# A change to a kernel

A Trainium2 kernel in Tile for eight cores. Each change is traced through the code before it is run; then its result is given, and at the end why.

## The inputs

From the reference program:

~~~python
D_MODEL = 2048
BATCH = 1
SEQ = 512
DEPTH = 1
CHUNK = 64
N_MIXERS = 2
N_RWKV = (DEPTH + N_MIXERS - 1) // N_MIXERS
N_MAMBA = DEPTH // N_MIXERS
RWKV_HEAD = 64
RWKV_HEADS = D_MODEL // RWKV_HEAD
LORA_DECAY = 96
LORA_ICLR = 96
LORA_VALUE = 64
LORA_GATE = 256
GN_EPS = 64e-5
SSM_INNER = 2 * D_MODEL
SSM_HEAD = 64
SSM_HEADS = SSM_INNER // SSM_HEAD
SSM_GROUPS = 8
SSM_HPG = SSM_HEADS // SSM_GROUPS
SSM_STATE = 128
SSM_CONV = 4
SSM_BC = SSM_GROUPS * SSM_STATE
SSM_CONV_DIM = SSM_INNER + 2 * SSM_BC
SSM_PROJ = SSM_INNER + SSM_CONV_DIM + SSM_HEADS
FFN_HIDDEN = 5504
FFN_CONV = 3
RMS_EPS = 1e-6
N_MOD = 6
kernel_name = "rwkv7_mamba2_convffn_sandwich_adaln_trunk"
~~~

The reference program's inputs, by name, type and shape, before any split over the cores:

~~~text
x: bfloat16 [1, 512, 2048]
c: bfloat16 [1, 2048]
ada_w: bfloat16 [2048, 12288]
ada_b: bfloat16 [12288]
ada_table: bfloat16 [1, 12288]
norm_mix_pre: bfloat16 [1, 2048]
norm_mix_post: bfloat16 [1, 2048]
norm_ffn_pre: bfloat16 [1, 2048]
norm_ffn_post: bfloat16 [1, 2048]
rwkv_mu: bfloat16 [1, 6, 2048]
rwkv_w_rkv: bfloat16 [1, 3, 2048, 2048]
rwkv_w0: bfloat16 [1, 2048]
rwkv_w1: bfloat16 [1, 2048, 96]
rwkv_w2: bfloat16 [1, 96, 2048]
rwkv_a0: bfloat16 [1, 2048]
rwkv_a1: bfloat16 [1, 2048, 96]
rwkv_a2: bfloat16 [1, 96, 2048]
rwkv_v0: bfloat16 [0, 2048]
rwkv_v1: bfloat16 [0, 2048, 64]
rwkv_v2: bfloat16 [0, 64, 2048]
rwkv_g1: bfloat16 [1, 2048, 256]
rwkv_g2: bfloat16 [1, 256, 2048]
rwkv_k_k: bfloat16 [1, 2048]
rwkv_k_a: bfloat16 [1, 2048]
rwkv_r_k: bfloat16 [1, 32, 64]
rwkv_ln_w: bfloat16 [1, 2048]
rwkv_ln_b: bfloat16 [1, 2048]
rwkv_w_o: bfloat16 [1, 2048, 2048]
ssm_w_in: bfloat16 [0, 2048, 10304]
ssm_conv_w: bfloat16 [0, 4, 6144]
ssm_conv_b: bfloat16 [0, 6144]
ssm_dt_bias: bfloat16 [0, 64]
ssm_a_log: bfloat16 [0, 64]
ssm_d: bfloat16 [0, 64]
ssm_norm: bfloat16 [0, 4096]
ssm_w_out: bfloat16 [0, 4096, 2048]
ffn_w_in: bfloat16 [1, 2048, 11008]
ffn_conv_w: bfloat16 [1, 3, 11008]
ffn_conv_b: bfloat16 [1, 11008]
ffn_w_out: bfloat16 [1, 5504, 2048]
~~~

## The kernel

This version passes the check below. Parts that the changes do not touch are left out, as marked.

~~~python
from contextlib import ExitStack
import ml_dtypes
import numpy as np
import concourse.bass as bass
from concourse import mybir
F = mybir.dt.float32
BF = mybir.dt.bfloat16
A = mybir.AluOpType
ACT = mybir.ActivationFunctionType
GROUPS = [list(range(8))]
ALL = ("core_a", "core_b", "hbm")
D = 2048
T = 512
EXPM05 = 0.6065306597126334
PSUM = bass.MemoryType.PSUM
def input_shard_spec():
    c2 = (None, ALL)
    return {
        "norm_mix_pre": c2,
        "norm_mix_post": c2,
        "norm_ffn_pre": c2,
        "norm_ffn_post": c2,
# ... lines 23 to 62 left out
def kernel(tc, ins, outs):
    nc = tc.nc
    V, S, G, PE = nc.vector, nc.scalar, nc.gpsimd, nc.tensor
# ... lines 66 to 72 left out
    def pool(name, bufs=1, space=None, stack=root, side="left"):
        if space is None:
            return stack.enter_context(tc.tile_pool(name=name, bufs=bufs, side=side))
        return stack.enter_context(tc.tile_pool(name=name, bufs=bufs, space=space, side=side))
    with root:
        cp = pool("cst")
        cb = cp.tile([128, cb_np.shape[1]], BF, name="cb")
        cf = cp.tile([128, cf_np.shape[1]], F, name="cf")
# ... lines 81 to 91 left out
        seg = cp.tile([128, T], BF, name="seg")
        G.memset(seg[:], 1.0)
        G.memset(seg[:, 0::32], 0.0)
        sel = cp.tile([8, 128], BF, name="sel")
        xr = cp.tile([128, 4, 256], BF, name="xr")
        frow = cp.tile([48, 128], BF, name="frow")
        st2 = cp.tile([128, 32], F, name="st2")
        crow = cp.tile([16, 128], BF, name="crow")
        nc.sync.dma_start(out=crow[:], in_=ins["c"].rearrange("o (k p) -> (o k) p", p=128))
        b20 = cp.tile([128, 4], F, name="b20")
# ... lines 102 to 106 left out
        th = cp.tile([16, 128], F, name="th")
# ... lines 108 to 114 left out
        xs = [xp.tile([128, D], BF, name=f"x{tb}") for tb in range(4)]
        csl = xp.tile([16, 128], BF, name="csl")
        adab = xp.tile([1, 2, 256], BF, name="adab")
        adat = xp.tile([1, 2, 256], BF, name="adat")
        nrow = xp.tile([1, 256], BF, name="nrow")
        badd = xp.tile([1, 2, 256], F, name="badd")
        mrow = xp.tile([1, 2, 256], F, name="mrow")
        srow = xp.tile([1, 2, 256], F, name="srow")
        grow = xp.tile([8, 512], F, name="grow")
        st = xp.tile([128, 8], F, name="st")
        ada1 = xp.tile([128, 16, 2, 256], BF, name="ada1")
# ... lines 126 to 138 left out
        for tb in range(4):
            nc.sync.dma_start(out=xs[tb][:], in_=ins["x"][0, tb * 128 : (tb + 1) * 128, :])
        vrow = cp.tile([128, 128], BF, name="vrow")
# ... lines 142 to 144 left out
        lw = hp_.tile([128, 16, 128], BF, name="lw")
        G.memset(lw[:], 0.0)
        hT = hp_.tile([128, 16, 520], BF, name="hT")
        xx = hp_.tile([128, 16, T], BF, name="xx")
# ... lines 149 to 152 left out
        w_rkv = hp_.tile([128, 3, 16, 256], BF, name="w_rkv")
        wv = ins["rwkv_w_rkv"][0].rearrange("j (k p) n -> j p k n", p=128)
        w2 = hp_.tile([96, 256], BF, name="w2")
        a2 = hp_.tile([96, 256], BF, name="a2")
        g2 = hp_.tile([128, 2, 256], BF, name="g2")
# ... lines 158 to 165 left out
        pst = ps_a.tile([128, 256], BF, name="pst")
        PE.transpose(pst[:, 0:16], csl[:], ident[0:16, 0:16])
        cT = cp.tile([128, 48], BF, name="cT")
        G.memset(cT[:, 16:48], 0.0)
        V.tensor_copy(cT[:, 0:16], pst[:, 0:16])
        pst2 = ps_a.tile([128, 256], BF, name="pst2")
        vT = cp.tile([128, 128], F, name="vT")
# ... lines 173 to 175 left out
        g1ps = ps_a.tile([1, 512], F, name="g1ps")
# ... lines 177 to 182 left out
        with tc.collective(replica_groups=GROUPS, shared_outs=[grow[:]], sems=1) as cc:
            inc = cc.remote_dma_broadcast_einops(
                grow[:], srow[:].rearrange("p j c -> p (j c)"), remote_sem=cc.sems[0], repeat="R p f -> S (R p) f")
            cc.wait_inc(cc.sems[0], inc, acquire=[grow[:]])
        G.tensor_copy(lw[0:1, 0, 0:56], grow[0:1, 0:56])
        G.tensor_copy(w_rkv[0:1, :, 0:16:8, 0:1], grow[0:1, 0:6].rearrange("p (a b c) -> p a b c", a=3, b=2))
# ... lines 189 to 200 left out
        for tb in range(4):
# ... lines 202 to 212 left out
        gps = ps_a.tile([128, 2, 2, 8], F, name="pst")
# ... lines 214 to 217 left out
        g1T = cp.tile([128, 2, 16], F, name="g1T")
        V.tensor_copy(g1T[:].rearrange("p j (r h) -> p j h r", h=2), gps[:])
        plo = ps_l.tile([128, T], F, name="pl")
        lsd = hp_.tile([64, T], BF, name="lsd")
        lab = hp_.tile([128, 520], BF, name="lab")
        G.memset(lab[:, 0:8], 0.0)
        def lora1(k):
            PE.matmul(plo[:], lhsT=lw[:, k, :], rhs=hT[:, k, 8:520], start=(k == 0), stop=(k == 15))
        for off, m, w in ((44, 3, 12), (32, 4, 12), (0, 5, 32)):
            V.tensor_tensor(lw[:, :, 64 + off : 64 + off + w], lw[:, :, off : off + w], muT[:, m, :].unsqueeze(2).broadcast_to([128, 16, w]), op=A.mult)
        for k in range(16):
            pt = ps_t.tile([128, T], BF, name="pt")
# ... lines 230 to 243 left out
        omka = cp.tile([128, 2], F, name="omka")
# ... lines 245 to 252 left out
        ms.enter_context(tc.manual_schedule(engines={mybir.EngineType.PE, mybir.EngineType.Activation, mybir.EngineType.DVE, mybir.EngineType.Pool}))
        S.activation(lab[:, 8:264], plo[:, 0:256], ACT.Copy)
        V.tensor_copy(lab[:, 264:520], plo[:, 256:512])
        ld = pp.tile([128, 2, T], F, name="ld", tag="ld")
        aT = pp.tile([128, 2, T], BF, name="aT")
        gT = pp.tile([128, 2, T], BF, name="gT")
        rT = pp.tile([128, 2, T], BF, name="rT")
        kT = pp.tile([128, 2, T], BF, name="kT")
        vvT = pp.tile([128, 2, T], BF, name="vvT")
        rh = pp.tile([128, 2, T], BF, name="rh")
# ... lines 263 to 267 left out
        zz = elp.tile([128, 8, D], BF, name="zz")
# ... lines 269 to 271 left out
        adab2 = elp.tile([1, 4, 256], BF, name="adab2")
        adat2 = elp.tile([1, 4, 256], BF, name="adat2")
        nrow2 = elp.tile([1, 3, 256], BF, name="nrow2")
        scs1 = ExitStack()
        sp1 = pool("scan1", stack=scs1, side="right")
        arz = sp1.tile([128, 2, 2, 4, 2, 128], BF, name="arz")
        def big(name, dt=BF, p_=None):
            return (p_ or sp1).tile([128, 2, T], dt, name=name)
        kk0, sq = big("kk0"), big("sq")
        rn = sp1.tile([128, 2, T], F, name="rn", tag="rn")
        rnb = big("rnb")
        cs = big("cs", F)
        e1s = sp1.tile([128, 2, 16, 34], BF, name="e1s")
# ... lines 285 to 288 left out
        pw0 = sp1.tile([128, 16, 2, 64], BF, name="pw0")
        def ch(t):
            return t.rearrange("p (n i) -> p n i", i=32)
        pre, done = {}, set()
        def premix(j, m):
            pre[j, m] = mq.tile([128, 2, T], BF, name=f"q{j}{m}")
            for i in range(2):
                k = 2 * m + i
                S.activation(pre[j, m][:, i, :], xx[:, k, :], ACT.Copy, scale=muT[:, j, k : k + 1])
                done.add((j, k))
        t1s = {}
        def mix(j, m):
            t1 = pre.pop((j, m), None) or mp.tile([128, 2, T], BF, name="t1")
            for i in range(2):
                k = 2 * m + i
                if (j == 1 and i and m > 1) or (j == 2 and m > 4):
                    S.activation(t1[:, i, :], xx[:, k, :], ACT.Copy, scale=muT[:, j, k : k + 1])
                elif (j, k) not in done:
                    V.tensor_scalar(t1[:, i, :], xx[:, k, :], muT[:, j, k : k + 1], None, op0=A.mult)
            pool_ = m in (((), (5,), (1, 3))[j] if j else (1, 3, 5, 7))
            (G if pool_ else V).tensor_tensor(t1[:], t1[:], hT[:, 2 * m : 2 * m + 2, 8:520], op=A.add)
            t1s[j, 2 * m], t1s[j, 2 * m + 1] = t1[:, 0, :], t1[:, 1, :]
        mixes = [(j, m) for j in (1, 0, 2) for m in range(8)]
        def ahead(n):
            while n > 0 and mixes:
                mix(*mixes.pop(0))
                n -= 1
        def project(j, dst, side=()):
            pr_ = [ps_r.tile([128, T], F, name=f"prk{c}") for c in range(2)]
            for k in range(16):
                for c in range(2):
                    PE.matmul(pr_[c][:], lhsT=w_rkv[:, j, k, c * 128 : (c + 1) * 128], rhs=t1s[j, k], start=(k == 0), stop=(k == 15))
                if k % 2:
                    ahead(1)
                for f in side[k : k + 1]:
                    f()
            for c in range(2):
                S.activation(dst[:, c, :], pr_[c][:], ACT.Copy)
# ... lines 327 to 340 left out
        def low_w(c):
            pz = ps_l.tile([128, T], F, name="pl")
            PE.matmul(pz[:], lhsT=w2[:, c * 128 : (c + 1) * 128], rhs=lgw[:], start=True, stop=True)
            S.activation(ld[:, c, :], pz[:], ACT.Sigmoid, bias=w0T[:, c : c + 1])
        def low_a(c):
            pz = ps_k.tile([128, T], F, name="pk")
            PE.matmul(pz[:], lhsT=a2[:, c * 128 : (c + 1) * 128], rhs=lga[:], start=True, stop=True)
            S.activation(aT[:, c, :], pz[:], ACT.Sigmoid, bias=a0T[:, c : c + 1])
        def low_g(c):
            cs_ = slice(c * 128, (c + 1) * 128)
            pz = ps_l.tile([128, T], F, name="pl")
            PE.matmul(pz[:], lhsT=g2[:, 0, cs_], rhs=lgg[:, 0, :], start=True, stop=False)
            PE.matmul(pz[:], lhsT=g2[:, 1, cs_], rhs=lgg[:, 1, :], start=False, stop=True)
            S.activation(gT[:, c, :], pz[:], ACT.Copy)
        def s_kk0():
            for c in range(2):
                V.tensor_scalar(kk0[:, c, :], kT[:, c, :], kkT[:, c : c + 1], None, op0=A.mult)
            S.activation(sq[:], kk0[:], ACT.Square)
        def s_norm():
            for c in range(2):
                pss = ps_k.tile([128, T], F, name="pk")
                PE.matmul(pss[:], lhsT=ones_bd, rhs=sq[:, c, :], start=True, stop=True)
                V.tensor_scalar(rn[:, c, :], pss[:], 1e-24, None, op0=A.max)
        def s_ln():
            S.activation(rnb[:], rn[:], ACT.Abs_reciprocal_sqrt)
        def s_cs(c):
            V.tensor_tensor_scan(cs[:, c, :], seg[:], ld[:, c, :], 0.0, op0=A.mult, op1=A.add)
        def s_exp(c):
            S.activation(e1[:, c], ch(cs[:, c, :]), ACT.Exp, scale=-EXPM05)
            S.activation(e2[:, c, :], cs[:, c, :], ACT.Exp, scale=EXPM05)
        def s_k2():
            for c in range(2):
                V.tensor_scalar(k2[:, c, :], aT[:, c, :], kaT[:, c : c + 1], omka[:, c : c + 1], op0=A.mult, op1=A.add)
            V.tensor_tensor(k2[:], k2[:], kT[:], op=A.mult)
        def s_kkn(c):
            V.tensor_tensor(kkn[:, c, :], kk0[:, c, :], rnb[:, c, :], op=A.mult)
            V.tensor_tensor(ch(ah[:, c, :]), ch(kkn[:, c, :]), e3[:, c], op=A.mult)
        def s_bh(c):
            V.tensor_tensor(bh[:, c, :], kkn[:, c, :], aT[:, c, :], op=A.mult)
            V.tensor_tensor(bh[:, c, :], bh[:, c, :], e2[:, c, :], op=A.mult)
        def s_arz(c):
            for par in range(2):
                z = slice(64 * par, 64 * par + 64)
                V.tensor_copy(arz[z, par, c, :, 0, :], ah[z, c, :].rearrange("p (t i) -> p t i", i=128))
        def s_pw(f, hf):
            pn = (ps_k if f else ps_l).tile([128, 8, 64], F, name="pk" if f else "pl")
            for g in range(8 * hf, 8 * hf + 8):
                tb, c, par = g // 4, g % 4 // 2, g % 2
                for b in range(2):
                    rs = slice(64 * b, 64 * b + 64)
                    a_, b_ = arz[:, par, c, tb, 0, rs], bh[:, c, 128 * tb + 64 * b : 128 * tb + 64 * b + 64]
                    PE.matmul(pn[rs, g - 8 * hf, :], lhsT=(a_, b_)[f], rhs=(b_, a_)[f], start=True, stop=True, skip_group_check=True)
            V.tensor_tensor(pw0[:, 8 * hf : 8 * hf + 8, f, :], pn[:], low_bd[:, 64 * f : 64 * f + 64].unsqueeze(1).broadcast_to([128, 8, 64]), op=A.mult)
        def s_rh(c):
            G.tensor_tensor(ch(rh[:, c, :]), ch(rT[:, c, :]), e1[:, c], op=A.mult)
        def s_arh(c):
            for par in range(2):
                z = slice(64 * par, 64 * par + 64)
                S.activation(arz[z, par, c, :, 1, :], rh[z, c, :].rearrange("p (t i) -> p t i", i=128), ACT.Copy)
        def seq(*fs):
            def run():
                for f in fs:
                    f()
            return run
        def L(f, *a):
            return lambda: f(*a)
        none = seq()
        ahead(1)
        plc = ps_l.tile([64, T], F, name="pl")
# ... lines 410 to 415 left out
        lgw = hp_.tile([96, T], BF, name="lgw")
        lga = hp_.tile([96, T], BF, name="lga")
        lgg = hp_.tile([128, 2, T], BF, name="lgg")
        with tc.collective(replica_groups=GROUPS, shared_outs=[lgw[:], lga[:], lgg[:]], sems=3) as cc:
            inc = cc.remote_dma_broadcast_einops(lgw[:], lsd[44:56, :], remote_sem=cc.sems[0], repeat="R i t -> S (R i) t")
            cc.wait_inc(cc.sems[0], inc, acquire=[lgw[:]])
            inc = cc.remote_dma_broadcast_einops(lga[:], lsd[32:44, :], remote_sem=cc.sems[1], repeat="R i t -> S (R i) t")
            cc.wait_inc(cc.sems[1], inc, acquire=[lga[:]])
            inc = cc.remote_dma_broadcast_einops(lgg[:], lsd[0:32, :], remote_sem=cc.sems[2], repeat="R (h i) t -> S (R i) h t", sizes={"h": 2})
            cc.wait_inc(cc.sems[2], inc, acquire=[lgg[:]])
        ahead(2)
        project(1, kT, [none] * 7 + [L(premix, 0, 1), none, L(premix, 0, 3), none, L(premix, 2, 1), none, L(premix, 2, 3)])
# ... lines 428 to 442 left out
        pw4 = sp.tile([128, 4, 16, 2, 64], BF, name="pw4", tag="pwa")
        pws = [pw0] + [pw4[:, i] for i in range(4)]
        qz = sp.tile([128, 2, 2, T], BF, name="qz", tag="qz")
        mbd = sp.tile([128, 16, 2, 128], BF, name="mbd", tag="mbd")
        bp, kp = big("bp"), big("kp")
        rk = big("rk", BF, sp)
        pcs = sp1.tile([128, 2, 16], F, name="pcs")
        pcb = sp1.tile([128, 2, 16], BF, name="pcb")
        dp = sp.tile([128, 16, 2, 64], BF, name="dp", tag="dp")
        x0 = sp.tile([128, 4, 2, 2, 128], BF, name="x0", tag="x0")
        wu = sp.tile([128, 4, 2, 2, 128], BF, name="wu", tag="wu")
        lkr = sp.tile([128, 4, 2, 2, 384], BF, name="lkr", tag="lkr")
        tok = {nm: sp.tile([128, 4, 2, 128], BF, name="tk_" + nm) for nm in ("v", "b", "k")}
        def centred_values():
            for hf in range(2):
                pt = ps1.tile([128, 2, 2, 128], F, name="p1")
                for i in range(2):
                    tb = 2 * hf + i
                    for c in range(2):
                        PE.matmul(pt[:, i, c, :], lhsT=vvT[:, c, tb * 128 : (tb + 1) * 128], rhs=cent_bd, start=True, stop=True)
                S.activation(tok["v"][:, 2 * hf : 2 * hf + 2], pt[:], ACT.Copy)
        def to_tokens(nm, srct):
            pt = ps1.tile([128, 4, 2, 128], BF, name="p1")
            for tb in range(4):
                for c in range(2):
                    PE.transpose(pt[:, tb, c, :], srct[:, c, tb * 128 : (tb + 1) * 128], ident)
            if nm == "a":
                V.tensor_copy(x0[:, :, :, :, 0:64], pt[:].rearrange("p t c (q j) -> p t c q j", q=2))
            else:
                S.activation(tok[nm][:], pt[:], ACT.Copy, scale=-1.0 if nm == "b" else 1.0)
        def score(i):
            tb, c = i // 2, i % 2
            ts_ = slice(tb * 128, (tb + 1) * 128)
            pks = [ps1.tile([128, 384], F, name="p1") for par in range(2)]
            zs = [slice(64 * par, 64 * par + 64) for par in range(2)]
            for par in range(2):
                PE.matmul(pks[par][:, 0:256], lhsT=kh[zs[par], c, ts_], rhs=arz[zs[par], par, c, tb].rearrange("p a i -> p (a i)"), start=True, stop=True)
            for par in range(2):
                PE.matmul(pks[par][:, 256:384], lhsT=bh[zs[par], c, ts_], rhs=arz[zs[par], par, c, tb, 1, :], start=True, stop=True)
            for par in range(2):
                V.tensor_tensor(lkr[:, tb, c, par, :], pks[par][:], m_k, op=A.mult)
        def lakv(tb):
            pv = ps1.tile([128, 2, 2, 64], F, name="p1")
            for c in range(2):
                for par in range(2):
                    PE.matmul(pv[:, c, par, :], lhsT=lkr[:, tb, c, par, 0:128], rhs=tok["v"][:, tb, c, 64 * par : 64 * par + 64], start=True, stop=True)
            S.activation(x0[:, tb, :, :, 64:128], pv[:], ACT.Copy)
# ... lines 490 to 507 left out
        def square(step, hf):
            cur, nx = pws[step], pws[step + 1]
            for f in range(2) if step < 3 else (0,):
                pn = psl.tile([128, 8, 64], F, name="pn")
                for g in range(8):
                    for b in range(2):
                        rs = slice(64 * b, 64 * b + 64)
                        PE.matmul(pn[rs, g, :], lhsT=cur[rs, 8 * hf + g, 1 - f, :], rhs=cur[rs, 8 * hf + g, f, :], start=True, stop=True, skip_group_check=True)
                S.activation(nx[:, 8 * hf : 8 * hf + 8, f, :], pn[:], ACT.Copy)
        inv = sp.tile([128, 5, 16, 32], BF, name="inv", tag="pwb")
        def inv_first():
            for cc_ in range(4):
                rs = slice(32 * cc_, 32 * cc_ + 32)
                V.tensor_tensor(inv[rs, 0], pw0[rs, :, 1, 32 * (cc_ % 2) : 32 * (cc_ % 2) + 32], ident[rs, rs].unsqueeze(1).broadcast_to([32, 16, 32]), op=A.add)
        def inv_step(step, hf):
            gs = slice(8 * hf, 8 * hf + 8)
            pn = psl.tile([128, 8, 32], F, name="pn")
            for g in range(8):
                for b in range(2):
                    rs = slice(64 * b, 64 * b + 64)
                    PE.matmul(pn[rs, g, :], lhsT=pws[step][rs, 8 * hf + g, 0, :], rhs=inv[rs, step - 1, 8 * hf + g, :], start=True, stop=True, skip_group_check=True)
            V.tensor_tensor(inv[:, step, gs, :], pn[:], inv[:, step - 1, gs, :], op=A.add)
        def apply(tb):
            px_ = psl.tile([128, 4, 128], F, name="pn")
            for h in range(4):
                for cc_ in range(4):
                    rs = slice(32 * cc_, 32 * cc_ + 32)
                    PE.matmul(px_[rs, h, :], lhsT=inv[rs, 4, 4 * tb + h, :], rhs=x0[rs, tb, h // 2, h % 2, :], start=True, stop=True, skip_group_check=True)
            dst = wu[:, tb].rearrange("p c q x -> p (c q) x")
            if tb % 2:
                V.tensor_copy(dst, px_[:])
            else:
                S.activation(dst, px_[:], ACT.Copy)
        gst = {}
        gev = sp1.tile([128, 2, 512], BF, name="gev", tag="rn")
        badd2 = pp.tile([1, 4, 256], F, name="badd2", tag="ld")
        grow2 = cp.tile([8, 1024], F, name="grow2")
        grow2b = cp.tile([8, 1024], BF, name="grow2b")
        def late_gemv(k0, n):
            for i in range(k0, min(k0 + n, 32)):
                hf, k = i // 16, i % 16
                if k == 0:
                    gst["ps"] = ps2.tile([128, 512], F, name="g2ps", tag="p2")
                z = slice(32 * (k % 4), 32 * (k % 4) + 32)
                PE.matmul(gst["ps"][z, :], lhsT=cT[:, k : k + 32], rhs=ats[hf][:, k, :, :].rearrange("p j c -> p (j c)"), start=(k < 4), stop=(k > 11), skip_group_check=True)
                if k == 15:
                    S.activation(gev[:, hf, :], gst["ps"][:], ACT.Copy)
        def late_sum(hf):
            sl = slice(2 * hf, 2 * hf + 2)
            gsum = ps2.tile([1, 512], F, name="gsum", tag="p2")
            PE.matmul(gsum[:], lhsT=cb[:, 1200:1201], rhs=gev[:, hf, :], start=True, stop=True)
            G.tensor_tensor(badd2[:, sl, :], adab2[:, sl, :], adat2[:, sl, :], op=A.add)
            V.tensor_tensor(badd2[:, sl, :], gsum[:].rearrange("p (j c) -> p j c", j=2), badd2[:, sl, :], op=A.add)
        def late_post():
            V.scalar_tensor_tensor(badd2[:, 2, :], badd2[:, 2, :], 1.0, nrow2[:, 1, :], op0=A.add, op1=A.mult)
            G.tensor_tensor(badd2[:, 0, :], badd2[:, 0, :], nrow2[:, 0, :], op=A.mult)
            G.tensor_tensor(badd2[:, 3, :], badd2[:, 3, :], nrow2[:, 2, :], op=A.mult)
            with tc.collective(replica_groups=GROUPS, shared_outs=[grow2[:]], sems=1) as cc:
                inc = cc.remote_dma_broadcast_einops(
                    grow2[:], badd2[:].rearrange("p j c -> p (j c)"), remote_sem=cc.sems[0], repeat="R p f -> S (R p) f")
                cc.wait_inc(cc.sems[0], inc, acquire=[grow2[:]])
            G.tensor_copy(grow2b[:], grow2[:])
        def bonus(c):
            pm = ps1.tile([128, T], F, name="p1")
            PE.matmul(pm[:], lhsT=ones_bd, rhs=rk[:, c, :], start=True, stop=True)
            S.activation(rk[:, c, :], pm[:], ACT.Copy)
            G.tensor_tensor(rk[:, c, :], rk[:, c, :], vvT[:, c, :], op=A.mult)
            G.tensor_scalar(rk[:, c, :], rk[:, c, :], lnb[:, c : c + 1], None, op0=A.add)
            G.tensor_tensor(rk[:, c, :], rk[:, c, :], gT[:, c, :], op=A.mult)
            G.tensor_scalar(gT[:, c, :], gT[:, c, :], lnw[:, c : c + 1], None, op0=A.mult)
        ms = ExitStack()
        ms.enter_context(tc.manual_schedule(engines={mybir.EngineType.PE, mybir.EngineType.Activation, mybir.EngineType.DVE}))
        def sqr(step, hf):
            return [L(square, step, hf)]
        def ivs(step, hf):
            return [L(inv_step, step, hf)]
        def gem(q):
            return [L(late_gemv, 4 * q, 4)]
# ... lines 586 to 595 left out
        late_gemv(4, 4)
        for n, fs in enumerate(slots):
            score(n)
            if n == 0:
                inv_first()
            for f in fs:
                f()
        nc.sync.dma_start(out=w_o, in_=ins["rwkv_w_o"][0].rearrange("(k p) n -> p k n", p=128))
        nc.sync.dma_start(out=sel[:], in_=sel_d[:])
        scs1.close()
        pc_.close()
        pf = ExitStack()
        psm = pool("psm", bufs=1, space=PSUM, stack=pf)
        pMN = psm.tile([128, 4, 2, 2, 2, 64], F, name="pMN")
        nt = sp.tile([128, 4, 4, 2, 64], BF, name="nt", tag="nt")
        def chunk_maps(tb):
            v = tb % 2
            def diag():
                for cc_ in range(4):
                    for par in range(2):
                        z = slice(64 * par, 64 * par + 64)
                        PE.matmul(pMN[z, cc_, v, 0], lhsT=ident[z, z], rhs=dp[z, 4 * tb + cc_, :, :], start=(v == 0), stop=False, skip_group_check=True)
            def outer(c):
                for op in range(3):
                    for par in range(2):
                        for cc_ in range(4):
# ... lines 622 to 628 left out
                            elif op == 1:
                                PE.matmul(pMN[z, cc_, v, 1, c], lhsT=Bt, rhs=wu[rs, tb, c, par, 64:128], start=False, stop=False, skip_group_check=True)
                            else:
                                PE.matmul(pMN[z, cc_, v, 1, c], lhsT=Kt, rhs=Vt, start=False, stop=(c == 1), skip_group_check=True)
            def evac_maps():
                for par in range(2):
                    z = slice(64 * par, 64 * par + 64)
                    dst = mbd[z, 4 * tb : 4 * tb + 4, :, 64 * par : 64 * par + 64]
                    S.activation(dst, pMN[z, :, v, 0], ACT.Copy)
                S.activation(nt[:, tb], pMN[:, :, v, 1], ACT.Copy)
            return diag, lambda: outer(0), lambda: outer(1), evac_maps
        maps = [chunk_maps(tb) for tb in range(4)]
        maps[0][0]()
# ... lines 642 to 645 left out
        for f in maps[0][3:] + maps[1][3:]:
            f()
        pcl.close()
        wip = pool("w_in", side="right")
        w_in = wip.tile([128, 16, 1392], BF, name="w_in")
# ... lines 651 to 653 left out
        for b in range(4):
            nc.sync.dma_start(out=xr[:, b, :], in_=xrv[bass.ds(rid, 1), 0, b].squeeze(0))
        G.memset(frow[:], 0.0)
        cw = ins["ffn_conv_w"].rearrange("o t (s r c) -> r o t s c", s=2, r=8)
        cbv = ins["ffn_conv_b"].rearrange("o (s r c) -> r o s c", s=2, r=8)
        for s in range(2):
            for t in range(4):
                src = (cw[bass.ds(rid, 1), 0, t, s, :] if t < 3 else cbv[bass.ds(rid, 1), 0, s, :])
                r0 = (s * 4 + t) * 6
                nc.sync.dma_start(out=frow[r0 : r0 + 5, :], in_=src[:, 0:640].rearrange("o (k p) -> (o k) p", p=128))
                nc.sync.dma_start(out=frow[r0 + 5 : r0 + 6, 0:48], in_=src[:, 640:688])
        def load_w_in(q):
            ks = slice(4 * q, 4 * q + 4)
            for s in range(2):
                src = wiv[bass.ds(rid, 1), :, ks, s, :].squeeze(0)
                nc.sync.dma_start(out=w_in[:, ks, 640 * s : 640 * s + 640], in_=src[:, :, 0:640])
                nc.sync.dma_start(out=w_in[:, ks, 1280 + 64 * s : 1328 + 64 * s], in_=src[:, :, 640:688])
        for q in range(4):
            load_w_in(q)
        pg = ExitStack()
        psy = pool("psy", bufs=1, space=PSUM, stack=pg, side="right")
        pss_ = pool("pss", bufs=1, space=PSUM, stack=pg, side="right")
        ps4 = pool("ps4", bufs=1, space=PSUM, stack=pg, side="right")
        yps = [psy.tile([128, T], F, name=f"y{c}") for c in range(2)]
        sal = sp.tile([128, 16, 2, 64], BF, name="sal", tag="pwa")
        def y_local(c, tb):
            ts_ = slice(tb * 128, (tb + 1) * 128)
            for par in range(2):
                z = slice(64 * par, 64 * par + 64)
                PE.matmul(yps[c][z, ts_], lhsT=wu[:, tb, c, par, 64:128], rhs=lkr[:, tb, c, par, 256:384], start=(tb == 0), stop=False, skip_group_check=True)
                PE.matmul(yps[c][z, ts_], lhsT=tok["v"][:, tb, c, 64 * par : 64 * par + 64], rhs=lkr[:, tb, c, par, 128:256], start=False, stop=False, skip_group_check=True)
        def q_map(c):
            def first():
                pq = ps4.tile([128, T], F, name="p3", tag="p3")
                qst[c] = pq
                for par in range(2):
                    z = slice(64 * par, 64 * par + 64)
                    PE.matmul(pq[z, :], lhsT=ident[z, z], rhs=rh[z, c, :], start=True, stop=False, skip_group_check=True)
            def second():
                pq = qst[c]
                for tb in range(4):
                    ts_ = slice(tb * 128, (tb + 1) * 128)
                    for par in range(2):
                        z = slice(64 * par, 64 * par + 64)
                        PE.matmul(pq[z, ts_], lhsT=wu[:, tb, c, par, 0:64], rhs=lkr[:, tb, c, par, 256:384], start=False, stop=(tb == 3), skip_group_check=True)
                for par in range(2):
                    z = slice(64 * par, 64 * par + 64)
                    S.activation(qz[z, par, c, :], pq[z, :], ACT.Copy)
            return [(0.43, first), (0.43, second)]
        qst = {}
        def state(ci):
            return nt[:, 0, 0] if ci == 1 else sal[:, ci]
        def y_state(ci):
            us = slice(ci * 32, ci * 32 + 32)
            for c in range(2):
                for par in range(2):
                    PE.matmul(yps[c][64 * par : 64 * par + 64, us], lhsT=state(ci)[:, c, :], rhs=qz[:, par, c, us], start=False, stop=(ci == 15), skip_group_check=True)
        gmb = cp.tile([128, 4, 256], BF, name="gmb")
        fT = cp.tile([128, 48], F, name="fT")
        def late_row(i):
            po = (pss_, ps4)[i].tile([128, 512], F, name=f"ro{i}", tag=("pS", "p3")[i])
            PE.matmul(po[:], lhsT=sel[:], rhs=grow2b[:, 512 * i : 512 * i + 512], start=True, stop=True)
            return lambda: S.activation(gmb[:, 2 * i : 2 * i + 2, :], po[:].rearrange("p (a c) -> p a c", a=2), ACT.Copy)
        def late_cols():
            pf_ = psq.tile([128, 48], BF, name="ro2", tag="pacc1")
            PE.transpose(pf_[:], frow[:], ident[0:48, 0:48])
            S.activation(fT[:], pf_[:], ACT.Copy)
        def yl(c, tb):
            return [(0.22, lambda: y_local(c, tb))]
        q0, q1 = q_map(0), q_map(1)
        for c in range(2):
            y_local(c, 0)
        q0[0][1]()
        def mp_(tb):
            a, b, c, e = maps[tb]
            return [(0.43, a), (0.2, b), (0.2, lambda: (c(), e()))]
        todo = (q0[1:] + yl(0, 1) + yl(1, 1) + mp_(2) + q1 + yl(0, 2) + yl(1, 2) + mp_(3) + yl(0, 3) + yl(1, 3))
        nxt = [1]
        for ci in range(16):
            tb, cc_ = ci // 4, ci % 4
            if 0 < ci < 15:
                pS = pss_.tile([128, 2, 64], F, name="pS", tag="pS")
                for c in range(2):
                    PE.matmul(pS[:, c, :], lhsT=mbd[:, ci, c, :], rhs=state(ci)[:, c, :], start=True, stop=True)
                V.tensor_tensor(sal[:, ci + 1], pS[:], nt[:, tb, cc_], op=A.add)
            budget = 0.4 if ci else 0
            while todo and budget > 0:
                cost, f = todo.pop(0)
                f()
                budget -= cost
            if not todo and ci > 11:
                for _ in range(3 if ci < 14 else 15):
                    if nxt[0] <= min(ci, 14):
                        y_state(nxt[0])
# ... lines 748 to 751 left out
        y_state(15)
        ms.close()
        pf.close()
        ps5 = pool("ps5", bufs=4, space=PSUM, stack=pg)
        yb = big("yb", BF, sp)
        yc2 = sp.tile([128, 2, T], BF, name="yc2", tag="x0")
        rsb = sp.tile([128, 2, T], BF, name="rsb", tag="wu")
        ybf = big("ybf", BF, sp)
        gn = ExitStack()
        gn.enter_context(tc.manual_schedule(engines={mybir.EngineType.PE, mybir.EngineType.Activation, mybir.EngineType.DVE}))
        lr = [late_row(i) for i in range(2)]
        for c in range(2):
            S.activation(yc2[:, c, :], yps[c][:], ACT.Square)
            V.tensor_tensor(ybf[:, c, :], yps[c][:], gT[:, c, :], op=A.mult)
        for c in range(2):
            pm = ps5.tile([128, T], F, name="p5")
# ... lines 768 to 771 left out
        for c in range(2):
            V.tensor_tensor(yb[:, c, :], ybf[:, c, :], rsb[:, c, :], op=A.mult)
            V.tensor_tensor(yb[:, c, :], yb[:, c, :], rk[:, c, :], op=A.add)
        gn.close()
        pg.close()
        part = sp.tile([128, 4, D], BF, name="part", tag="pwb")
        rc = sp.tile([128, 4, 8, 256], BF, name="rc", tag="pwa")
        pho = ExitStack()
        pso = pool("pso", bufs=4, space=PSUM, stack=pho)
        psq = pool("psq", bufs=1, space=PSUM, stack=pho)
        uu = sp.tile([128, 4, 256], F, name="uu", tag="wu")
        junk2 = cp.tile([128, 256], BF, name="junk2")
        x1 = sp.tile([128, 4, 256], F, name="x1", tag="qz")
        xn2 = sp.tile([128, 4, 256], BF, name="xn2", tag="x0")
        h2s = sp.tile([128, 4, 16, 16], BF, name="h2s", tag="nt")
        h2a = sp.tile([128, 4, 8, 16, 16], BF, name="h2a", tag="lkr")
        def piece(t, tb):
            return t[:, 128 * tb : 128 * tb + 128]
        def rstd(dst, src, pr):
            PE.matmul(pr, lhsT=pairm, rhs=src, start=True, stop=True)
            S.activation(dst, pr, ACT.Abs_reciprocal_sqrt, bias=b20[:, 2:3])
        prs = psq.tile([128, 8], F, name="prs")
        paccs = {}
        def acc_pe(tb):
            paccs[tb] = psq.tile([128, 256], F, name=f"pacc{tb % 2}", tag=f"pacc{tb % 2}")
            for r in range(8):
                PE.matmul(paccs[tb][:], lhsT=ident, rhs=rc[:, tb, r, :], start=(r == 0), stop=(r == 7))
        def acc_post(tb):
            S.activation(junk2[:], paccs[tb][:], ACT.Square, accum_out=st2[:, tb : tb + 1])
            V.tensor_tensor(uu[:, tb, :], paccs[tb][:], gmb[:, 0, :], op=A.mult)
        def acc_rows(tb):
            acc_pe(tb)
            acc_post(tb)
        def pair_stat(p, n):
            o = 8 * n + 2 * p
            rstd(st2[:, o + 4 : o + 6], st2[:, o : o + 2], prs[:, 4 * n + 2 * p : 4 * n + 2 * p + 2])
        def pair_res(p):
            for tb in (2 * p, 2 * p + 1):
                V.scalar_tensor_tensor(x1[:, tb, :], uu[:, tb, :], st2[:, 4 + tb : 5 + tb], xr[:, tb, :], op0=A.mult, op1=A.add)
                S.activation(junk2[:], x1[:, tb, :], ACT.Square, accum_out=st2[:, 8 + tb : 9 + tb])
            for tb in (2 * p, 2 * p + 1):
                V.tensor_tensor(uu[:, tb, :], x1[:, tb, :], gmb[:, 2, :], op=A.mult)
        def pair_xn(p):
            for tb in (2 * p, 2 * p + 1):
                V.scalar_tensor_tensor(xn2[:, tb, :], uu[:, tb, :], st2[:, 12 + tb : 13 + tb], gmb[:, 1, :], op0=A.mult, op1=A.add)
        def pair_tr(p):
            for tb in (2 * p, 2 * p + 1):
                ph2 = psq.tile([128, 2, 128], BF, name=f"ph2{tb % 2}", tag=f"pacc{tb % 2}")
                for g in range(2):
                    PE.transpose(ph2[:, g, :], xn2[:, tb, 128 * g : 128 * g + 128], ident)
                dst = h2s[:, tb].rearrange("p (h g) q -> p g h q", g=2)
                src = ph2[:].rearrange("p g (q h) -> p g h q", h=8)
                if tb % 2:
                    S.activation(dst, src, ACT.Copy)
                else:
                    V.tensor_copy(dst, src)
        with tc.collective(replica_groups=GROUPS, shared_outs=[rc[:], h2a[:]], sems=8) as cc:
            def project_o(tb):
                pos = [pso.tile([128, 512], F, name="po") for _ in range(4)]
                def mm(n, c):
                    PE.matmul(pos[n][:], lhsT=piece(yb[:, c, :], tb), rhs=w_o[:, c, n * 512 : (n + 1) * 512], start=(c == 0), stop=(c == 1))
# ... lines 833 to 835 left out
                for n in range(4):
                    po = pos[n]
                    for c in range(1 if tb == 0 else 0, 2):
                        mm(n, c)
                    if n % 2:
                        S.activation(part[:, tb, n * 512 : (n + 1) * 512], po[:], ACT.Copy)
                    else:
                        V.tensor_copy(part[:, tb, n * 512 : (n + 1) * 512], po[:])
                inc = cc.remote_dma_broadcast_einops(
                    rc[:, tb], part[:, tb, :], remote_sem=cc.sems[tb],
                    rearrange="R (S p) (h c) -> S (p h) R c", sizes={"h": 8, "S": 8})
                cc.wait_inc(cc.sems[tb], inc, acquire=[rc[:, tb]])
            def send_h2(f):
                inc = cc.remote_dma_broadcast_einops(
                    h2a[:, f].rearrange("p r k t -> p r (k t)"), h2s[:, f].rearrange("p k t -> p (k t)"), remote_sem=cc.sems[4 + f], repeat="R p f -> S p R f")
                cc.wait_inc(cc.sems[4 + f], inc, acquire=[h2a[:, f]])
            with tc.manual_schedule():
                project_o(0)
                project_o(1)
# ... lines 855 to 875 left out
                send_h2(3)
        pho.close()
        V.tensor_copy(w_out[0:1, :, 0:1], h2a[0:1, 3, 7, 0:6, 0:1])
        nc.sync.dma_start(out=w_out[:, 0:5, :], in_=ins["ffn_w_out"][0, 0:640, :].rearrange("(k p) n -> p k n", p=128))
        for z0 in (0, 64):
            nc.sync.dma_start(out=w_out[z0 : z0 + 48, 5, :], in_=ins["ffn_w_out"][0, 640:688, :])
        ffs = ExitStack()
        fp = pool("ffn", bufs=2, stack=ffs)
        cvs = [pp.tile([128, 2, T], F, name="cv0", tag="ld"), sp.tile([128, 2, T], F, name="cv1", tag="x0")]
        tgs = sp.tile([128, 2, T], F, name="tg", tag="dp")
        pfi = ExitStack()
        psu = pool("psu", bufs=3, space=PSUM, stack=pfi)
        psv = pool("psv", bufs=4, space=PSUM, stack=pfi)
        psp = pool("psp", space=PSUM, stack=pfi)
        hid = sp.tile([128, 6, T], BF, name="hid", tag="mbd")
        def conv(ps, n, s, j):
            u = fp.tile([128, 528], BF, name=f"u{s}")
            G.memset(u[0:n, 0:16], 0.0)
            S.activation(u[0:n, 16:528], ps, ACT.Copy)
            o = cvs[s][:, j % 2]
            w = [fT[0:n, (s * 4 + t) * 6 + j : (s * 4 + t) * 6 + j + 1] for t in range(4)]
            V.tensor_scalar(o[0:n, :], u[0:n, 16:528], w[2], w[3], op0=A.mult, op1=A.add)
            V.scalar_tensor_tensor(o[0:n, :], u[0:n, 15:527], w[1], o[0:n, :], op0=A.mult, op1=A.add)
            V.scalar_tensor_tensor(o[0:n, :], u[0:n, 14:526], w[0], o[0:n, :], op0=A.mult, op1=A.add)
            return o
        for j in (0, 5, 1, 2, 3, 4):
            n = 128 if j < 5 else 48
            if j < 5:
                cols = [(128 * j, 128), (640 + 128 * j, 128)]
            else:
                cols = [(1280, 112)]
            pus = [psu.tile([128, T], F, name="pu") for _ in cols]
            for f in range(2) if j == 0 else (None,):
                for pu, (o, m) in zip(pus, cols):
                    for k in range(16):
# ... lines 911 to 916 left out
            gsrc = pus[0][0:n, :]
            vsrc = pus[1][0:n, :] if j < 5 else pus[0][64:112, :]
            cg = conv(gsrc, n, 0, j)
            cv = conv(vsrc, n, 1, j)
# ... lines 921 to 925 left out
        fr_ = pp.tile([128, 4, 256], BF, name="fr", tag="aT")
        fr = [fr_[:, i] for i in range(4)]
        fin = sp.tile([128, 4, 8, 256], BF, name="fin", tag="pwa")
        xo_ = sp.tile([128, 4, 256], BF, name="xo", tag="nt")
        xo = [xo_[:, i] for i in range(4)]
        pr4 = psp.tile([128, 4], F, name="pr4")
        ov = out.rearrange("o (b r q) (h c) -> o b (q h) r c", b=4, r=8, h=8)
        def ffn_out(tb, mid=None, then=None):
            pvs = [psv.tile([128, 512], F, name="pv") for _ in range(4)]
            def mm(j, nq):
                z = slice(0, 128) if j < 5 else slice(64 * (nq % 2), 64 * (nq % 2) + 48)
                PE.matmul(pvs[nq][:], lhsT=piece(hid[z, j, :], tb), rhs=w_out[z, j, nq * 512 : (nq + 1) * 512], start=(j == 5 if tb else j == 0), stop=(j == 4))
            def evac_part(nq):
                if nq % 2:
                    S.activation(part[:, tb, nq * 512 : (nq + 1) * 512], pvs[nq][:], ACT.Copy)
                else:
                    V.tensor_copy(part[:, tb, nq * 512 : (nq + 1) * 512], pvs[nq][:])
            order = (0, 5, 1, 2, 3, 4)
            if tb == 0:
                for j in order:
                    for nq in range(4):
                        mm(j, nq)
            for nq in range(4):
                if tb > 0:
                    if nq % 2 == 0:
                        mm(5, nq)
                        mm(5, nq + 1)
                    for j in range(5):
                        mm(j, nq)
                if nq == 0 and mid is not None:
                    rows_b(mid)
                    then()
                    if mid == 1:
                        store_behind(0)
                evac_part(nq)
        rcf = sp.tile([128, 8, 256], BF, name="rcf", tag="lkr")
        def send_last():
            with tc.collective(replica_groups=GROUPS, shared_outs=[rcf[:], fin[:, 2]], sems=2) as cc:
                i0 = cc.remote_dma_broadcast_einops(
                    rcf[:], part[:, 3, :], remote_sem=cc.sems[0], rearrange="R (S p) (h c) -> S (p h) R c", sizes={"h": 8, "S": 8})
                i1 = cc.remote_dma_broadcast_einops(fin[:, 2], xo[2], remote_sem=cc.sems[1], repeat="R p f -> S p R f")
                cc.wait_inc(cc.sems[0], i0, acquire=[rcf[:]])
                cc.wait_inc(cc.sems[1], i1, acquire=[fin[:, 2]])
            nc.sync.dma_start(out=ov[0, 2], in_=fin[:, 2])
            pl_ = psv.tile([128, 512], F, name="pv")
            for r in range(8):
                PE.matmul(pl_[:, 0:256], lhsT=ident, rhs=rcf[:, r, :], start=(r == 0), stop=(r == 7))
            S.activation(junk2[:], pl_[:, 0:256], ACT.Square, accum_out=st2[:, 19:20])
            V.tensor_tensor(uu[:, 3, :], pl_[:, 0:256], gmb[:, 3, :], op=A.mult)
        def send(sc, gs):
            outs_ = [fr[t] for t in sc] + [fin[:, t] for t in gs]
            with tc.collective(replica_groups=GROUPS, shared_outs=outs_, shared_ins=[part[:, t, :] for t in sc], sems=len(outs_)) as cc:
                inc = {}
                for i, t in enumerate(sc):
                    inc[i] = cc.remote_dma_broadcast_einops(
                        fr[t], part[:, t, :], remote_sem=cc.sems[i],
                        reduce="R (S p) (h c) -> S (p h) c", sizes={"h": 8, "S": 8}, op=A.add)
                for i, t in enumerate(gs):
                    i += len(sc)
                    inc[i] = cc.remote_dma_broadcast_einops(fin[:, t], xo[t], remote_sem=cc.sems[i], repeat="R p f -> S p R f")
                for i, t in enumerate(sc):
                    cc.wait_inc(cc.sems[i], inc[i], acquire=[fr[t]], acquire_for_writing=[part[:, t, :]])
                for i, t in enumerate(gs):
                    i += len(sc)
                    cc.wait_inc(cc.sems[i], inc[i], acquire=[fin[:, t]])
            for t in gs:
                if t == 3:
                    nc.sync.dma_start(out=ov[0, t], in_=fin[:, t])
        def store_behind(t):
            V.tensor_copy(fin[0:1, t, 0, 0:1], fin[0:1, t, 0, 0:1])
            nc.sync.dma_start(out=ov[0, t], in_=fin[:, t])
        def rows_a(tb):
            S.activation(junk2[:], fr[tb], ACT.Square, accum_out=st2[:, 16 + tb : 17 + tb])
            V.tensor_tensor(uu[:, tb, :], fr[tb], gmb[:, 3, :], op=A.mult)
        def rows_b(tb):
            rstd(st2[:, 20 + tb : 21 + tb], st2[:, 16 + tb : 17 + tb], pr4[:, tb : tb + 1])
            V.scalar_tensor_tensor(xo[tb], uu[:, tb, :], st2[:, 20 + tb : 21 + tb], x1[:, tb, :], op0=A.mult, op1=A.add)
        with tc.manual_schedule(engines={mybir.EngineType.PE, mybir.EngineType.Activation, mybir.EngineType.DVE}):
            ffn_out(0)
            S.activation(st2[:, 31:32], hid[:, 4, 0:1], ACT.Abs_reciprocal_sqrt, scale=0.0, bias=b20[:, 1:2])
            send([0], [])
            ffn_out(1)
            rows_a(0)
            ffn_out(2, 0, lambda: send([1], [0]))
            rows_a(1)
            ffn_out(3, 1, lambda: send([2], [1]))
            rows_a(2)
            rows_b(2)
            store_behind(1)
            send_last()
            rows_b(3)
            send([], [3])
        pfi.close()
        ffs.close()
        scs.close()
        pps.close()
~~~

## The check

Each version is built for the chip and then run in the instruction-level simulator with its race detector on. The run must end, and the outputs must be finite and agree with the reference within bounds. A version can fail by a data race, a semaphore race, a deadlock, NaN or inf, wrong values, a read of memory that it has not written, or a refusal by the build. The simulator fills memory that was never written with NaN and refuses most reads of bytes that still belong to an earlier tile. Tile gives a tile its slot at its first write; tiles of one tag take their slots in the order in which the code first writes them, while other ready work may be reordered; a deadlock over slots is found when the kernel is built. The race detector takes semaphore waits and drains, with what follows from them, as order. Queue order serves between TensorE's matmuls and transposes, except in the row-tile case below; on another engine it does not order a compute instruction's write after an earlier compute instruction's read, whatever the distance. It also counts as data races, when nothing orders them, two engines on one PSUM bank and 32-partition quadrant, reads included; two matmuls from different row tiles of one tiling mode into one bank and quadrant; and two Pool instructions in which different Q7 cores both read or both write the same 16 partitions, the cores being counted from each operand's start partition. A wait on an engine's compute instruction covers its earlier compute instructions. Most reads of SBUF or PSUM bytes last written under another tensor's name are refused, padding included.

## Change 1, to the kernel above

~~~diff
--- before.py
+++ after.py
@@ -959,62 +959,56 @@
                         store_behind(0)
                 evac_part(nq)
         rcf = sp.tile([128, 8, 256], BF, name="rcf", tag="lkr")
-        def send_last():
-            with tc.collective(replica_groups=GROUPS, shared_outs=[rcf[:], fin[:, 2]], sems=2) as cc:
-                i0 = cc.remote_dma_broadcast_einops(
-                    rcf[:], part[:, 3, :], remote_sem=cc.sems[0], rearrange="R (S p) (h c) -> S (p h) R c", sizes={"h": 8, "S": 8})
-                i1 = cc.remote_dma_broadcast_einops(fin[:, 2], xo[2], remote_sem=cc.sems[1], repeat="R p f -> S p R f")
-                cc.wait_inc(cc.sems[0], i0, acquire=[rcf[:]])
-                cc.wait_inc(cc.sems[1], i1, acquire=[fin[:, 2]])
-            nc.sync.dma_start(out=ov[0, 2], in_=fin[:, 2])
+        def scatter(t):
+            if t < 3:
+                inc = cc.remote_dma_broadcast_einops(
+                    fr[t], part[:, t, :], remote_sem=cc.sems[t], reduce="R (S p) (h c) -> S (p h) c", sizes={"h": 8, "S": 8}, op=A.add)
+                cc.wait_inc(cc.sems[t], inc, acquire=[fr[t]], acquire_for_writing=[part[:, t, :]])
+            else:
+                inc = cc.remote_dma_broadcast_einops(
+                    rcf[:], part[:, t, :], remote_sem=cc.sems[t], rearrange="R (S p) (h c) -> S (p h) R c", sizes={"h": 8, "S": 8})
+                cc.wait_inc(cc.sems[t], inc, acquire=[rcf[:]])
+        def gather(t):
+            inc = cc.remote_dma_broadcast_einops(fin[:, t], xo[t], remote_sem=cc.sems[4 + t], repeat="R p f -> S p R f")
+            cc.wait_inc(cc.sems[4 + t], inc, acquire=[fin[:, t]])
+        def rows_last():
             pl_ = psv.tile([128, 512], F, name="pv")
             for r in range(8):
                 PE.matmul(pl_[:, 0:256], lhsT=ident, rhs=rcf[:, r, :], start=(r == 0), stop=(r == 7))
             S.activation(junk2[:], pl_[:, 0:256], ACT.Square, accum_out=st2[:, 19:20])
             V.tensor_tensor(uu[:, 3, :], pl_[:, 0:256], gmb[:, 3, :], op=A.mult)
-        def send(sc, gs):
-            outs_ = [fr[t] for t in sc] + [fin[:, t] for t in gs]
-            with tc.collective(replica_groups=GROUPS, shared_outs=outs_, shared_ins=[part[:, t, :] for t in sc], sems=len(outs_)) as cc:
-                inc = {}
-                for i, t in enumerate(sc):
-                    inc[i] = cc.remote_dma_broadcast_einops(
-                        fr[t], part[:, t, :], remote_sem=cc.sems[i],
-                        reduce="R (S p) (h c) -> S (p h) c", sizes={"h": 8, "S": 8}, op=A.add)
-                for i, t in enumerate(gs):
-                    i += len(sc)
-                    inc[i] = cc.remote_dma_broadcast_einops(fin[:, t], xo[t], remote_sem=cc.sems[i], repeat="R p f -> S p R f")
-                for i, t in enumerate(sc):
-                    cc.wait_inc(cc.sems[i], inc[i], acquire=[fr[t]], acquire_for_writing=[part[:, t, :]])
-                for i, t in enumerate(gs):
-                    i += len(sc)
-                    cc.wait_inc(cc.sems[i], inc[i], acquire=[fin[:, t]])
-            for t in gs:
-                if t == 3:
-                    nc.sync.dma_start(out=ov[0, t], in_=fin[:, t])
+        def store(t):
+            nc.sync.dma_start(out=ov[0, t], in_=fin[:, t])
         def store_behind(t):
             V.tensor_copy(fin[0:1, t, 0, 0:1], fin[0:1, t, 0, 0:1])
-            nc.sync.dma_start(out=ov[0, t], in_=fin[:, t])
+            store(t)
         def rows_a(tb):
             S.activation(junk2[:], fr[tb], ACT.Square, accum_out=st2[:, 16 + tb : 17 + tb])
             V.tensor_tensor(uu[:, tb, :], fr[tb], gmb[:, 3, :], op=A.mult)
         def rows_b(tb):
             rstd(st2[:, 20 + tb : 21 + tb], st2[:, 16 + tb : 17 + tb], pr4[:, tb : tb + 1])
             V.scalar_tensor_tensor(xo[tb], uu[:, tb, :], st2[:, 20 + tb : 21 + tb], x1[:, tb, :], op0=A.mult, op1=A.add)
-        with tc.manual_schedule(engines={mybir.EngineType.PE, mybir.EngineType.Activation, mybir.EngineType.DVE}):
+        with tc.collective(
+            replica_groups=GROUPS, shared_outs=[fr_[:, 0:3], rcf[:], fin[:]], shared_ins=[part[:, t, :] for t in range(3)], sems=8
+        ) as cc, tc.manual_schedule(engines={mybir.EngineType.PE, mybir.EngineType.Activation, mybir.EngineType.DVE}):
             ffn_out(0)
             S.activation(st2[:, 31:32], hid[:, 4, 0:1], ACT.Abs_reciprocal_sqrt, scale=0.0, bias=b20[:, 1:2])
-            send([0], [])
+            scatter(0)
             ffn_out(1)
             rows_a(0)
-            ffn_out(2, 0, lambda: send([1], [0]))
+            ffn_out(2, 0, lambda: (scatter(1), gather(0)))
             rows_a(1)
-            ffn_out(3, 1, lambda: send([2], [1]))
+            ffn_out(3, 1, lambda: (scatter(2), gather(1), store_behind(0)))
             rows_a(2)
             rows_b(2)
             store_behind(1)
-            send_last()
+            scatter(3)
+            gather(2)
+            store(2)
+            rows_last()
             rows_b(3)
-            send([], [3])
+            gather(3)
+            store(3)
         pfi.close()
         ffs.close()
         scs.close()
~~~

### Trace

1. The hunks in order.
   - `send_last` goes, and with it a two-semaphore collective over `rcf` and `fin[:, 2]`.
   - `scatter(t)` is new: a reduce into `fr[t]` from `part[:, t, :]` on `cc.sems[t]` for t<3, and a rearrange into `rcf` on `cc.sems[3]`.
   - `gather(t)` is new: `xo[t]` into `fin[:, t]` on `cc.sems[4 + t]`.
   - `rows_last` keeps the tail of `send_last`: `pl_` in tag `pv`, `junk2`, `st2[:, 19:20]`, `uu[:, 3, :]`.
   - `send` goes, and with it a collective per call, each with `shared_ins=[part[:, t, :] for t in sc]`.
   - `store` is new, and `store_behind` uses it.
   - The driver opens one collective with 8 semaphores before `ffn_out(0)`. Its shared_outs are `fr_[:, 0:3]`, `rcf`, `fin`; its shared_ins are `part[:, 0..2, :]`.
   - The callback of `ffn_out(3, ...)` gains `store_behind(0)`.

2. Semaphore indices. Scatters use 0, 1, 2, 3 and gathers use 4, 5, 6, 7, against `sems=8`. Each is used by one transfer and one `wait_inc` with the `inc` that the transfer returned. No semaphore serves two transfers, so no wait can be met by another transfer's increments. The closing lines are `cc.sems[t]` and `cc.sems[4 + t]`.

3. Names. `scatter` and `gather` read `cc` as a variable of the enclosing function. `with tc.collective(...) as cc, tc.manual_schedule(...)` binds it before the first call. `conv` and the `ffn_out` loops do not rebind `cc`; the loop variable elsewhere is `cc_`. The name resolves to the new collective.

4. Slots. `fr_` is [128,4,256] in tag `aT`; `fin` follows `rc` in `pwa`; `rcf` follows `h2a` in `lkr`. `rcf` is now shared from before `ffn_out(0)`. Does that meet a live `h2a`? `h2a` feeds the up-projection loop `for j in (0, 5, 1, 2, 3, 4)` and the six-element copy into `w_out`; both are written before the collective. `rc` is read by `acc_pe`, also earlier. `rcf` takes 8*256*2 = 4096 bytes, and its declaration is unchanged. No cycle over slots appears.

5. `store_behind(0)` twice. The kept context in `ffn_out` is `if mid == 1: store_behind(0)`, and the callback for mid=1 now ends in `store_behind(0)` too. So t=0 is stored twice. Is that a race on `ov[0, 0]` or on `fin`? The second `V.tensor_copy(fin[0:1, t, 0, 0:1], ...)` writes bytes that the first DMA reads, so it waits for that DMA's completion. The second DMA reads the byte the copy wrote, so it starts after the copy. The second store is thus behind the first through tracked dependencies, with the same bytes. It is redundant and harmless to the values.

6. Last trips. `rows_a(2)`, `rows_b(2)`, `store_behind(1)`, `scatter(3)`, `gather(2)`, `store(2)`, `rows_last()`, `rows_b(3)`, `gather(3)`, `store(3)`. `part[:, 3]` is written by `evac_part` in `ffn_out(3)`, before the scatter reads it. This one is a push: each core writes its own slice into `rcf` of the others, with R as a destination axis, and `part` is not in shared_ins for t=3. The only thing peers must promise is that `rcf` is free, which holds from the entry of the collective. `xo[2]` comes from `rows_b(2)`, `xo[3]` from `rows_b(3)`. `pl_` takes the next `pv` slot, as before. These parts are ordered.

7. The reduce, t=0, 1, 2. The source is `part[:, t, :]`, listed as `shared_ins`, and the wait carries `acquire_for_writing=[part[:, t, :]]`. A shared input that must be taken back before writing is one that other cores read: each core sums the eight cores' slices into its own `fr[t]`, with no R axis in the destination. The push transfers in this kernel (`rc`, `h2a`, `rcf`, `fin` among them) list none of their sources in shared_ins. The other reading, eight cores accumulating by themselves into one `fr[t]`, would lose additions: the Trainium skill's DMA page says an accumulate reads its destination and writes it later, with nothing held in between.

8. What tells a core that a peer's `part[:, t]` is written? In the version before, `send([0], [])` opened its collective after `ffn_out(0)`, so the entry of that collective came after the `evac_part` writes, and its ready signal could carry "my `part[:, 0]` is filled". The same holds for `send([1], [0])` in `ffn_out(2)`, after `ffn_out(1)`, and for `send([2], [1])`, after `ffn_out(2)`. Each entry removed takes one such cross-core order away.

9. The new order on one core: enter the collective with `part[:, 0..2, :]` given as shared inputs; then `ffn_out(0)` writes `part[:, 0, 0:512]` on VectorE, `512:1024` on ScalarE, and so on; then `scatter(0)`. The entry depends on earlier accesses of `part`, which are `project_o`'s evacuations of the mixer output (`part[:, tb, n * 512 : ...]`) and its broadcasts that read them. So the bytes promised at entry are the old mixer partial sums, not the FFN's.

10. Does another line bridge the gap? For t=0, core A's reduce is issued after core A's own `evac_part` writes, through the local dependency on `part[:, 0, :]`. Core B's ACT and DVE writes of its `part[:, 0]` are on other engines of another core. Between the entry and `scatter(0)` there is no transfer and no `wait_inc`, so nothing printed carries B's progress to A. For t=1, `wait_inc(cc.sems[0], ...)` and `rows_a(0)` follow `ffn_out(1)`; a completed reduce 0 shows peers past `ffn_out(0)`, not past `ffn_out(1)`. For t=2, the wait for reduce 1 likewise precedes nothing about `part[:, 2]` in a peer. The gap exists three times.

11. The write side is unordered too. `evac_part` in `ffn_out(0)` writes `part[:, 0, :]` while it is out as a shared input, with no `acquire_for_writing` before it; the first such acquire is inside `scatter(0)`, after the write. Could the builder refuse a write to a lent tensor? The Trainium skill does not say, so a refusal remains possible.

12. Values, if nothing flagged the access: a core that runs ahead would sum a late peer's mixer partials. These are finite, as `part[:, 0..2]` was filled in `project_o`, so the result would be wrong numbers, not NaN.

13. Weighing. The semaphores, slots, names and the double store hold. The reduces for t=0..2 read peers' `part[:, t]` with no order after the peers' ACT and DVE writes, because the only handshake moved to before those writes. A race detector that follows semaphore order meets this at `scatter(0)` whatever the timing. The forecast is a data race; a refusal at build for writing a shared input comes next, then wrong values. The weak point is that a per-transfer handshake inside the reduce is not visible in the printed lines.

Verdict before the run: it fails with a data race (chance of passing: 22 in 100).

### Result

The version failed with a data race.

~~~text
concourse.bass_interp.WorkerRaceCondition: Worker process crashed during simulation: 1 (exit code 1), 2 (exit code 1), 3 (exit code 1), 4 (exit code 1), 6 (exit code 1), 7 (exit code 1), 8 (exit code 1)
Worker 1 raised bass_rust.RaceCondition: Multi-core race on part_2065: prior op issued by core 0, current op issued by core 4 (detected on core 0)
READ(part_2065) without proper synchronization with prior op WRITE(part_2065) which is core 0 DVE instruction #237, but this READ is only synchronized with core 0 DVE instructions through #221.
Prior Instruction I-2615 : DVE TensorCopy wait:S[PE_88]>=1481 out=[dt.bfloat16@part_2065_set:[[8192, 128], [1, 512]]] in=[dt.float32@pv_2587_set:[[512, 128], [1, 512]]]  update:S[DVE_88]++1 layer=timed_kernel
Current Instruction I-2620 :  PL RemoteDMABroadcastHostgenTriggerAnt wait:S[monotonic_255]>=R[Pool_monotonic_255_cnt] out=[dt.bfloat16@fr_2578_set:[[1024, 128], [1, 256]]] in=[dt.bfloat16@part_2065_set:[[8192, 128], [1, 2048]]] contiguous_bytes=512 remote_sem=106 remote_sem_name=collective_5_88 local_sem_update=SyncUpdate(sync_type='semaphore', id=123, ant_name='DMAHOSTGEN2_88', update_mode='sem-add-imm', update_value=16, update_reg=None) src_stride_d=4194304 src_stride_i=262144 src_stride_j=512 dst_stride_s=0 dst_stride_i=2097152 dst_stride_j=262144 dim_i=16 dim_j=8 dst_shared=False cce=1 cce [cut]
Prior Instruction Traceback:
File "kernel.py", line 994, in kernel
ffn_out(0)
File "kernel.py", line 960, in ffn_out
evac_part(nq)
File "kernel.py", line 942, in evac_part
V.tensor_copy(part[:, tb, nq * 512 : (nq + 1) * 512], pvs[nq][:])
Current Instruction Traceback:
File "kernel.py",
~~~

## Trying a fix

Steps 8 to 10 found it. The reader is core 4's reduce into fr_2578; the late write is core 0's I-2615, DVE #237, `evac_part` in `ffn_out(0)`; the read is ordered only through #221. Pushing `part` into receiver buffers removes every remote read.

~~~diff
--- before.py
+++ after.py
@@ -924,6 +924,4 @@
             if j == 5:
                 S.activation(hid[64:112, j, :], hid[0:48, j, :], ACT.Copy)
-        fr_ = pp.tile([128, 4, 256], BF, name="fr", tag="aT")
-        fr = [fr_[:, i] for i in range(4)]
         fin = sp.tile([128, 4, 8, 256], BF, name="fin", tag="pwa")
         xo_ = sp.tile([128, 4, 256], BF, name="xo", tag="nt")
@@ -959,23 +957,12 @@
                         store_behind(0)
                 evac_part(nq)
-        rcf = sp.tile([128, 8, 256], BF, name="rcf", tag="lkr")
+        rcf = sp.tile([128, 4, 8, 256], BF, name="rcf", tag="lkr")
         def scatter(t):
-            if t < 3:
-                inc = cc.remote_dma_broadcast_einops(
-                    fr[t], part[:, t, :], remote_sem=cc.sems[t], reduce="R (S p) (h c) -> S (p h) c", sizes={"h": 8, "S": 8}, op=A.add)
-                cc.wait_inc(cc.sems[t], inc, acquire=[fr[t]], acquire_for_writing=[part[:, t, :]])
-            else:
-                inc = cc.remote_dma_broadcast_einops(
-                    rcf[:], part[:, t, :], remote_sem=cc.sems[t], rearrange="R (S p) (h c) -> S (p h) R c", sizes={"h": 8, "S": 8})
-                cc.wait_inc(cc.sems[t], inc, acquire=[rcf[:]])
+            inc = cc.remote_dma_broadcast_einops(
+                rcf[:, t], part[:, t, :], remote_sem=cc.sems[t], rearrange="R (S p) (h c) -> S (p h) R c", sizes={"h": 8, "S": 8})
+            cc.wait_inc(cc.sems[t], inc, acquire=[rcf[:, t]])
         def gather(t):
             inc = cc.remote_dma_broadcast_einops(fin[:, t], xo[t], remote_sem=cc.sems[4 + t], repeat="R p f -> S p R f")
             cc.wait_inc(cc.sems[4 + t], inc, acquire=[fin[:, t]])
-        def rows_last():
-            pl_ = psv.tile([128, 512], F, name="pv")
-            for r in range(8):
-                PE.matmul(pl_[:, 0:256], lhsT=ident, rhs=rcf[:, r, :], start=(r == 0), stop=(r == 7))
-            S.activation(junk2[:], pl_[:, 0:256], ACT.Square, accum_out=st2[:, 19:20])
-            V.tensor_tensor(uu[:, 3, :], pl_[:, 0:256], gmb[:, 3, :], op=A.mult)
         def store(t):
             nc.sync.dma_start(out=ov[0, t], in_=fin[:, t])
@@ -984,11 +971,14 @@
             store(t)
         def rows_a(tb):
-            S.activation(junk2[:], fr[tb], ACT.Square, accum_out=st2[:, 16 + tb : 17 + tb])
-            V.tensor_tensor(uu[:, tb, :], fr[tb], gmb[:, 3, :], op=A.mult)
+            pl_ = psv.tile([128, 512], F, name="pv")
+            for r in range(8):
+                PE.matmul(pl_[:, 0:256], lhsT=ident, rhs=rcf[:, tb, r, :], start=(r == 0), stop=(r == 7))
+            S.activation(junk2[:], pl_[:, 0:256], ACT.Square, accum_out=st2[:, 16 + tb : 17 + tb])
+            V.tensor_tensor(uu[:, tb, :], pl_[:, 0:256], gmb[:, 3, :], op=A.mult)
         def rows_b(tb):
             rstd(st2[:, 20 + tb : 21 + tb], st2[:, 16 + tb : 17 + tb], pr4[:, tb : tb + 1])
             V.scalar_tensor_tensor(xo[tb], uu[:, tb, :], st2[:, 20 + tb : 21 + tb], x1[:, tb, :], op0=A.mult, op1=A.add)
         with tc.collective(
-            replica_groups=GROUPS, shared_outs=[fr_[:, 0:3], rcf[:], fin[:]], shared_ins=[part[:, t, :] for t in range(3)], sems=8
+            replica_groups=GROUPS, shared_outs=[rcf[:], fin[:]], sems=8
         ) as cc, tc.manual_schedule(engines={mybir.EngineType.PE, mybir.EngineType.Activation, mybir.EngineType.DVE}):
             ffn_out(0)
@@ -1006,5 +996,5 @@
             gather(2)
             store(2)
-            rows_last()
+            rows_a(3)
             rows_b(3)
             gather(3)
~~~

Each core now pushes only its own `part[:, t]`, after its local evacuations, into a separate `rcf[:, t]` free since entry; the receiver waits before summing. `rcf` grows to 16384 bytes, exactly the size of `h2a` in tag `lkr`. Three more `pv` tiles rotate through four slots, each after the evacuation of its predecessor, so no cycle is expected. A second fault around `fin` or the doubled `store_behind(0)` is the main risk. Chance of passing: 80 in 100.

The patched version passed the check.

The run confirms that the pushes leave no order missing; the patched version was not run on a chip. The patch cures the fault and keeps the single collective with eight semaphores. It gives up the summing inside the transfer: `rcf` holds four pieces in place of one, and TensorE now sums t=0, 1 and 2 as well, with 24 more matmuls. The doubled `store_behind(0)` stays, and one of the two calls could go.

## Why change 1 failed

A broadcast with `reduce=` is a read of the peers' sources, so each core's writes to what it lists in `shared_ins` must be ordered before the peers' reads. In the printed code only the entry of a collective opened after those writes gives that order. `wait_inc`, as used here, does not supply it. The rule comes from the settled meaning of `reduce=` and from the message. Before the change, each `send` opened its own collective after the `ffn_out` that filled its source.

The printed code shows harm on a chip too: a core that runs ahead may pull a late peer's old mixer sums from `part` (not run).

The trace in hindsight. Steps 7 to 10 decided it.

Step 10 has one false phrase: "`wait_inc(cc.sems[0], ...)` and `rows_a(0)` follow `ffn_out(1)`". That `wait_inc` stands inside `scatter(0)`, before `ffn_out(1)`, and executes nothing by itself; `rows_a(0)` does follow. The gap at t=1 stands regardless.

The result settles the refusal doubt in step 11, since the build went through to simulation, and the closing doubt about a handshake inside the reduce: none covers the write that the message names. The gaps at t=1 and t=2 and the values of step 12 were not shown by a run of their own. The double `store_behind(0)` of step 5 is still in the patched version, which passed, so it was no second fault for the check.

To carry over. When several collectives are merged into one opened earlier, check for each `reduce=` broadcast that the entry, or some other order across the cores, still comes between every core's writes to the source listed in `shared_ins` and the peers' reads of it.
